# A change to a kernel

A Trainium2 kernel in Tile. Each change is traced through the code before it is run; then its result is given, and at the end why.

## The inputs

From the reference program:

~~~python
D_MODEL = 1024
BATCH = 1
SEQ = 512
DEPTH = 2
N_MIXERS = 2
RMS_EPS = 1e-6
GM_CHUNK = 128
GM_WIDTH = 2 * D_MODEL
GM_GROUPS = 8
GM_GROUP_DIM = GM_WIDTH // GM_GROUPS
RET_QK_DIM = 256
RET_HEADS = D_MODEL // RET_QK_DIM
RET_V_DIM = 2 * D_MODEL // RET_HEADS
RET_CHUNK = 128
ROPE_BASE = 10000.0
D_FF = 4 * D_MODEL
N_A = (DEPTH + 1) // 2
N_B = DEPTH // 2
kernel_name = "hybrid_gmlp_retention_trunk"
_drawn_inputs = setup_inputs
def setup_inputs(seed: int = 0) -> dict:
    key = jax.random.key(seed)
    ks = jax.random.split(key, 16)
    f32 = jnp.float32
    nrm = lambda k, shape, scale: jax.random.normal(k, shape, f32) * scale
    return {
        "x": nrm(ks[0], (BATCH, SEQ, D_MODEL), 1.0),
        "norm_mix_g": 1.0 + nrm(ks[1], (DEPTH, D_MODEL), 0.02),
        "norm_ffn_g": 1.0 + nrm(ks[2], (DEPTH, D_MODEL), 0.02),
        "a_w_in": nrm(ks[3], (N_A, D_MODEL, 2 * GM_WIDTH), D_MODEL ** -0.5),
        "a_b_in": nrm(ks[4], (N_A, 2 * GM_WIDTH), 0.02),
        "a_v_norm_g": 1.0 + nrm(ks[5], (N_A, GM_WIDTH), 0.02),
        "a_w_s": nrm(ks[6], (N_A, GM_GROUPS, GM_CHUNK, GM_CHUNK), GM_CHUNK ** -0.5),
        "a_b_s": 1.0 + nrm(ks[7], (N_A, GM_GROUPS, GM_CHUNK), 0.02),
        "a_w_out": nrm(ks[8], (N_A, GM_WIDTH, D_MODEL), GM_WIDTH ** -0.5),
        "b_w_in": nrm(ks[9], (N_B, D_MODEL, 2 * RET_HEADS * (RET_QK_DIM + RET_V_DIM)), D_MODEL ** -0.5),
        "b_head_norm_g": 1.0 + nrm(ks[10], (N_B, RET_HEADS * RET_V_DIM), 0.02),
        "b_w_out": nrm(ks[11], (N_B, RET_HEADS * RET_V_DIM, D_MODEL), (RET_HEADS * RET_V_DIM) ** -0.5),
        "mlp_w1": nrm(ks[12], (DEPTH, D_MODEL, D_FF), D_MODEL ** -0.5),
        "mlp_w2": nrm(ks[13], (DEPTH, D_FF, D_MODEL), D_FF ** -0.5),
        "final_norm_g": 1.0 + nrm(ks[14], (D_MODEL,), 0.02),
    }
def setup_inputs(seed=0):
    import zlib
    import numpy as np
    out = dict(_drawn_inputs(seed))
    spreads = {}
    factors = {'a_b_in': 2.947,
     'a_v_norm_g': 16.573,
     'a_b_s': 18.127,
     'b_head_norm_g': 147.601,
     'final_norm_g': 23.462,
     'norm_ffn_g': 4.578}
    for name, (base, spread) in spreads.items():
        noise = np.random.default_rng([zlib.crc32(name.encode()), seed]).standard_normal(out[name].shape)
        drawn = base * np.exp(spread * noise) if base else spread * noise
        out[name] = __import__('jax').numpy.asarray(drawn.astype(out[name].dtype))
    for name, factor in factors.items():
        out[name] = (out[name] * factor).astype(out[name].dtype)
    return out
~~~

## The kernel

This version passes the check below. Parts that the changes do not touch are left out, as marked.

~~~python
from contextlib import ExitStack
import numpy as np
import concourse.bass as bass
import concourse.tile as tile
from concourse import mybir
from concourse.masks import make_identity
from concourse._compat import with_exitstack
F32 = mybir.dt.float32
F32R = mybir.dt.float32r
I32 = mybir.dt.int32
AF = mybir.ActivationFunctionType
ALU = mybir.AluOpType
PSUM = bass.MemoryType.PSUM
P = 128
T = 512
D = 1024
KD = D // P
NT = T // P
FF = 4096
GW = 2048
H = 4
DK = 256
DV = 512
EPS = 1e-6
class Raw:
    def __init__(self, src, parts=1, adds=(), over=None):
        self.src, self.parts, self.tile, self.done = src, parts, None, 0
        self.adds, self.over, self.next, self.slot, self.split, self.uses = adds, over, None, None, 0, 0
        if over is not None:
            over.next = self
    def free(self):
        return self.split >= self.uses and (self.next is None or self.next.free())
class Piece:
    def __init__(self, raw, view, shape, raws=(), make=None, over=None):
        self.raws, self.view, self.shape = [raw, *raws], view, shape
        self.make, self.over = make, over
        self.src = self.hi = self.lo = None
def pieces_f(w, rows, cols):
    out = []
    for c in range(cols[0], cols[1], 256):
        raw = Raw(w[rows[0] : rows[1], c : c + 256].rearrange("(k p) n -> p k n", p=P))
        for i in range(2):
            out.append(Piece(raw, (slice(None), slice(None), slice(i * P, (i + 1) * P)), [P, 8, P]))
    return out
def pieces_t(w, rows, cols, parts=1):
    out = []
    for r in range(rows[0], rows[1], 512):
        raw = Raw(w[r : r + 512, cols[0] : cols[1]].rearrange("(k p) n -> p k n", p=P), parts)
        for i in range(2):
            out.append(Piece(raw, (slice(None), slice(2 * i, 2 * i + 2), slice(None)), [P, 2, 512]))
    return out
def pieces_o(w, rows, cols):
    out = []
    for c in range(cols[0], cols[1], 512):
        raw = Raw(w[rows[0] : rows[1], c : c + 512].rearrange("(k p) n -> p k n", p=P))
        for i in range(2):
            out.append(Piece(raw, (slice(None), slice(None), slice(i * 256, (i + 1) * 256)), [P, 4, 256]))
    return out
@with_exitstack
def trunk(ctx, tc, x, norm_mix_g, norm_ffn_g, a_w_in, a_b_in, a_v_norm_g, a_w_s, a_b_s, a_w_out,
          b_w_in, b_head_norm_g, b_w_out, mlp_w1, mlp_w2, final_norm_g, trig, decay, out):
    nc = tc.nc
# ... lines 63 to 69 stand in the diff
    extra = []
    def big(shape, dt, name):
        return bigp.tile(shape, dt, tag="big", name=name)
    def tmp(name, tag, bufs=2):
# ... lines 74 to 81 stand in the diff
        return psum.tile([P, 512], F32, tag="mis", name=name, bufs=2)
    def f32(ap):
        return ap.bitcast(F32)
    ident = keep.tile([P, P], F32, name="ident")
    onesr = keep.tile([P, P], F32R, name="onesr")
    rows = keep.tile([P, P], F32, name="rows")
    rows2 = keep.tile([16, P], F32, name="rows2")
    gT = keep.tile([P, 80], F32, name="gT")
    wide = keep.tile([P, D], F32, name="wide")
    rbc, r2bc = wide[:, 0:T], wide[:, T:D]
    r4 = keep.tile([P, NT], F32, name="r4")
    rh4 = keep.tile([P, NT], F32, name="rh4")
    ssqv = keep.tile([P, NT, 4], F32, name="ssqv")
    rs4 = keep.tile([P, NT], F32, name="rs4")
    ssf = keep.tile([P, NT, 2], F32, name="ssf")
    ms0 = keep.tile([P, NT], F32, name="ms0")
    mhalf = keep.tile([P, NT], F32, name="mhalf")
    keep.tile([P, 336], F32, name="fill")
    xT2 = [big([P, 4, T], F32, f"xT{b}") for b in range(2)]
    xT = [xT2[k // 4][:, k % 4, :] for k in range(KD)]
    hH, hL = [None] * KD, [None] * KD
    make_identity(nc, ident)
    nc.gpsimd.memset(rows, 1.0)
    nc.gpsimd.memset(mhalf, -0.5)
    vecs = [
        norm_mix_g.rearrange("l (k p) -> (l k) p", p=P),
        norm_ffn_g.rearrange("l (k p) -> (l k) p", p=P),
        a_v_norm_g.rearrange("l (k p) -> (l k) p", p=P),
        b_head_norm_g.rearrange("l (k p) -> (l k) p", p=P),
        a_b_in[0:1, 0:GW].rearrange("l (k p) -> (l k) p", p=P),
    ]
    nc.scalar.dma_start(out=rows2, in_=vecs[0])
    nc.scalar.activation(ssqv[:, 0, :], mhalf, AF.Gelu_apprx_tanh)
    nc.scalar.copy(out=onesr, in_=rows)
    MIX, FFN, VG, HG, BU = 0, 16, 32, 48, 64
    order, steps, raws, pending = [], [], [], []
    pos = {"raw": 0, "piece": 0, "low": 0, "done": 0}
    def load_part(r):
        s = r.src.shape[1] // r.parts
        i = r.done
        nc.sync.dma_start(out=r.tile[:, i * s : (i + 1) * s, :], in_=r.src[:, i * s : (i + 1) * s, :])
        r.done += 1
    def place(r):
        a, shape, name = raws.index(r), [P] + list(r.src.shape[1:]), f"raw{raws.index(r)}"
        if r.next is not None:
            return big(shape, F32, name)
        used = [x.slot for x in raws[:a] if x.slot is not None and not x.free()]
        if used.count("own") < 2:
            r.slot = "own"
            return wts.tile(shape, F32, tag="raw", name=name, bufs=2)
        for i, t in enumerate(extra):
# ... lines 133 to 136 left out
    def load_raws():
        while pos["raw"] < len(raws):
            r = raws[pos["raw"]]
            if r.over is not None:
                if r.over.split < r.over.uses:
                    return
                r.tile, r.done = r.over.tile, r.parts
            elif r.tile is None:
                t = place(r)
                if t is None:
                    return
                r.tile = t
            while r.done < r.parts:
                load_part(r)
            for src in r.adds:
                nc.gpsimd.dma_start(out=r.tile, in_=src, accum_op=ALU.add)
            pos["raw"] += 1
    def prep_tiles(i):
        p = order[i]
        p.hi = wts.tile(p.shape, F32R, tag="wH", name=f"wH{i}", bufs=4)
        p.lo = wts.tile(p.shape, F32R, tag="wL", name=f"wL{i}", bufs=3)
    def prep(upto, low=None):
        low = upto if low is None else low
        while pos["piece"] < min(upto, len(order)):
            p = order[pos["piece"]]
            if p.over is not None:
                lower(order.index(p.over) + 1)
            while any(raws.index(r) >= pos["raw"] for r in p.raws):
                load_raws()
                if any(raws.index(r) >= pos["raw"] for r in p.raws):
                    lower(pos["low"] + 1)
            prep_tiles(pos["piece"])
            p.src = p.make() if p.make else p.raws[0].tile[p.view]
            nc.scalar.copy(out=p.hi, in_=p.src)
            pos["piece"] += 1
        lower(low)
    def lower(low):
        while pos["low"] < min(low, len(order)):
            p = order[pos["low"]]
            nc.vector.tensor_sub(out=p.lo, in0=p.src, in1=f32(p.hi))
            for r in p.raws:
# ... lines 178 to 180 left out
    def launch(g):
        if next(g, "end") != "end":
            pending.append(g)
    def advance():
        for g in list(pending):
            if next(g, "end") == "end":
                pending.remove(g)
    def flush():
        while pending:
            advance()
# ... lines 191 to 193 left out
    def step(fn, *ps):
        for p in ps:
            order.append(p)
            raws.extend(r for r in p.raws if r not in raws)
            for r in p.raws:
                r.uses += 1
        steps.append((fn, ps))
    def do(fn):
        step(lambda: fn())
    def mm3(ps, ah, al, bh, bl, start, stop, resumed=False):
        for i, (a, b) in enumerate(((ah, bh), (ah, bl), (al, bh))):
            nc.tensor.matmul(ps, lhsT=a, rhs=b, start=start and i == 0, stop=stop and i == 2, skip_group_check=resumed)
    state = {}
    def norm_chunk(k, gcol):
        norm_split(k, gcol)
        squares(k, gcol)
    def fresh_h(k):
        if k % 4 == 0:
            for h, n in ((hH, "hH"), (hL, "hL")):
                t = big([P, 4, T], F32R, f"{n}{k}")
                h[k : k + 4] = [t[:, i, :] for i in range(4)]
    def norm_split(k, gcol):
        fresh_h(k)
        g = gT[:, gcol + k : gcol + k + 1]
        nc.vector.tensor_scalar_mul(hH[k], xT[k], g)
        nc.vector.scalar_tensor_tensor(out=hL[k], in0=xT[k], scalar=g, in1=f32(hH[k]), op0=ALU.mult, op1=ALU.subtract)
    def squares(k, gcol):
        if k == 0:
            state["ssq"] = tmp(f"ssq{gcol}", "ssq", 1)
            nc.scalar.activation(state["ssq"], xT[k], AF.Square)
        else:
            sq = tmp(f"sq{gcol}_{k}", "sq")
            nc.scalar.activation(sq, xT[k], AF.Square)
            nc.gpsimd.tensor_tensor(out=state["ssq"], in0=state["ssq"], in1=sq, op=ALU.add)
    def rsqrt(dst, a, n):
        nc.gpsimd.tensor_tensor(out=dst, in0=a, in1=mhalf[:, 0:n], op=ALU.pow)
    def over_tokens(v):
        return v.unsqueeze(2).broadcast_to([P, NT, P])
    def by_token(v):
        return v.rearrange("p (n j) -> p n j", j=P)
    diag_mask = ident.unsqueeze(1).broadcast_to([P, NT, P])
    def split(src, name, low=nc.vector):
        tag = "uz" if src.shape[1] == T else "small"
        hi, lo = [work.tile(list(src.shape), F32R, tag=tag, name=f"{name}_{i}", bufs=2) for i in range(2)]
        nc.scalar.copy(out=hi, in_=src)
        low.tensor_tensor(out=lo, in0=src, in1=f32(hi), op=ALU.subtract)
        return hi, lo
    def stats(ssq, dst, scale, name):
        hi, lo = split(ssq, f"st_{name}", nc.gpsimd)
        yield
        ps = mis(f"st_{name}")
        nc.tensor.matmul(ps, lhsT=onesr, rhs=hi, start=True, stop=False)
        nc.tensor.matmul(ps, lhsT=onesr, rhs=lo, start=False, stop=True)
# ... lines 247 to 256 left out
            dg = work.tile([P, T], F32R, tag="uz", name=f"dg{len(d)}_{name}", bufs=2)
# ... lines 258 to 260 left out
        ps = mis(f"bc_{name}")
        nc.tensor.matmul(ps, lhsT=onesr, rhs=d[0], start=True, stop=False)
        nc.tensor.matmul(ps, lhsT=onesr, rhs=d[1], start=False, stop=True)
        nc.scalar.copy(out=dst, in_=ps)
# ... lines 265 to 273 left out
    def mm_o(p, t, ps, bH, bL):
        ts = slice(t * P, (t + 1) * P)
        for k in range(4):
            mm3(ps, p.hi[:, k, ts], p.lo[:, k, ts], bH[:, k, :], bL[:, k, :], k == 0, k == 3)
    def feat(p, bufs, evac, name, behind=None, bank=acc):
        def run(p):
            ps = bank(name)
            mm_f(p, ps, *bufs(), range(8), 7)
            advance()
            refill()
            if behind:
                behind()
            launch(evac(ps))
        step(run, p)
    def feat_late(p, q, bufs, evacs, name, cut, behind=None):
# ... lines 289 to 301 left out
    def tokens(plist, bufs, evac, name, behind=None, last=None, banks=(acc,) * 4):
        accs = {}
        behind = behind or {}
        def one(i):
            def run(p):
                if i == 0:
                    for n in range(NT):
                        accs[n] = banks[n](f"{name}_{n}")
                aH, aL = bufs()
                for n in range(NT):
                    s = slice(n * P, (n + 1) * P)
                    for k in range(2):
                        kk = 2 * i + k
                        mm3(accs[n], aH[kk][:, s], aL[kk][:, s], p.hi[:, k, :], p.lo[:, k, :], kk == 0, kk == 7)
                advance()
                refill()
                if i in behind:
                    behind[i]()
                if i == 3:
                    for n in range(NT):
                        launch(evac(n, accs[n]))
            return run
# ... lines 324 to 327 left out
    def hs():
# ... lines 329 to 343 left out
        ps = mis(f"g_t{lo}")
        nc.tensor.transpose(ps[:, 0:n], src[0:n, :], ident[0:n, 0:n])
        nc.vector.tensor_copy(gT[:, lo:hi], ps[:, 0:n])
    def x_chunk(k, first=None):
        ps = (mis, acc)[k // 2 % 2](f"xt{k}")
# ... lines 349 to 402 left out
    def gate(f):
        j, c, g = f // 4, f % 4, f // 2
        ps = mis(f"sg{f}")
        for n in range(NT):
            nc.tensor.matmul(ps[:, n * P : (n + 1) * P], lhsT=v_raw[j][:, n, c * P : (c + 1) * P], rhs=bx["ws"][:, 1, g, :], start=True, stop=True)
        def gen():
            if c == 0:
                yH[j] = big([P, 4, T], F32R, f"yH{j}")
                yL[j] = big([P, 4, T], F32R, f"yL{j}")
            s = zt(f"sg{f}")
            nc.vector.scalar_tensor_tensor(
                out=s.rearrange("p (n t) -> p n t", t=P),
                in0=ps.rearrange("p (n t) -> p n t", t=P),
                scalar=gT[:, VG + f : VG + f + 1],
                in1=bx["bs"][:, g : g + 1, :].broadcast_to([P, NT, P]),
                op0=ALU.mult,
                op1=ALU.add,
            )
            nc.gpsimd.tensor_tensor(out=s, in0=s, in1=gu[j][:, c, :], op=ALU.mult)
            yield
            nc.scalar.copy(out=yH[j][:, c, :], in_=s)
            yield
            nc.vector.tensor_sub(out=yL[j][:, c, :], in0=s, in1=f32(yH[j][:, c, :]))
        launch(gen())
    def evac_x(gcol=None, scaled=False):
        def ev(i, ps):
            if scaled:
                t = tmp(f"xs{i}", "uz")
                nc.vector.tensor_mul(t, ps, r2bc)
                nc.vector.tensor_add(xT[i], xT[i], t)
            else:
                nc.vector.tensor_add(xT[i], xT[i], ps)
            if gcol is not None:
                norm_chunk(i, gcol)
        return ev
    def out_piece(p, i, h, name, gcol=None, between=None, behind=None, act=None, bank=acc, scaled=False):
        ev = evac_x(gcol, scaled)
        hi, lo = act or (yH, yL)
        def run(p):
            for t in range(2):
                ps = bank(f"{name}{h}_{i}{t}")
                mm_o(p, t, ps, hi[h], lo[h])
                if t == 1:
                    advance()
                    refill()
                    if behind:
                        behind()
                elif between:
                    between()
                ev(2 * i + t, ps)
        step(run, p)
    def nxt(g, times=1):
        return lambda: [next(g, None) for _ in range(times)]
    nrm = norm("mix0")
    vl = [pieces_t(win, (0, D), (GW + 512 * j, GW + 512 * (j + 1)), parts=4 if j == 0 else 1) for j in range(4)]
    accs0 = {}
    def two_chunks(i):
# ... lines 460 to 462 left out
        for k in (2 * i, 2 * i + 1):
            squares(k, MIX)
    def first_chunk(k):
        p = order[0]
        x_chunk(k, [lambda: nc.scalar.copy(out=p.hi[:, k, :], in_=p.raws[0].tile[:, k, :]),
                    lambda: nc.vector.tensor_sub(out=p.lo[:, k, :], in0=p.raws[0].tile[:, k, :], in1=f32(p.hi[:, k, :]))])
    def v0(i):
        def run(p):
            if i == 0:
                for n in range(NT):
                    accs0[n] = acc(f"v0_{n}")
            if i in (1, 2):
                two_chunks(i)
            for k in range(2):
                kk = 2 * i + k
                if i == 0 and k == 1:
                    two_chunks(0)
                if i == 3:
                    prep(5 + k)
                    if k == 0:
                        squares(6, MIX)
                        squares(7, MIX)
                    else:
                        next(nrm)
                wh, wl = p.hi[:, k, :], p.lo[:, k, :]
                for j, (h, w) in enumerate(((hH, wh), (hH, wl), (hL, wh))):
                    if kk == 0 and j == 1:
                        first_chunk(1)
                    for n in range(NT):
                        nc.tensor.matmul(accs0[n], lhsT=h[kk][:, n * P : (n + 1) * P], rhs=w, start=kk == 0 and j == 0, stop=kk == 7 and j == 2)
                if i == 2 and k == 0:
                    columns(rows, 16, 80)
            if i == 3:
                next(nrm)
                for n in range(NT):
                    launch(evac_v(0)(n, accs0[n]))
                next(nrm)
        return run
    for i, p in enumerate(vl[0]):
        step(v0(i), p)
    tokens(vl[1], hs, evac_v(1), "v1", banks=(acc, acc, mis, mis))
    tokens(vl[2], hs, evac_v(2), "v2", {0: nxt(nrm), 1: ws_prep})
    tokens(vl[3], hs, evac_v(3), "v3")
    ul = [pieces_f(win, (0, D), (512 * j, 512 * (j + 1))) for j in range(4)]
    ol = [pieces_o(a_w_out[0], (512 * j, 512 * (j + 1)), (0, D)) for j in range(4)]
    def U(j, i, f=None):
        feat(ul[j][i], hs, evac_u(4 * j + i), f"u{j}_{i}", (lambda: gate(f)) if f is not None else None)
    def O(j, i, f=None):
        out_piece(ol[j][i], i, j, "o", FFN if j == 3 else None, behind=(lambda: gate(f)) if f is not None else None)
    do(advance)
    U(0, 0)
    do(v_stats)
# ... lines 515 to 517 left out
    for i in range(4):
        U(1, i, i)
        if i == 1:
            do(lambda: v_scale(1))
    U(2, 0, 4)
    U(2, 1)
    do(lambda: v_scale(2))
# ... lines 525 to 530 left out
    do(advance)
    for i in range(4):
        O(1, i, 8 + i)
        if i == 2:
            do(lambda: v_scale(3))
    U(3, 2)
    U(3, 3, 12)
    for i in range(4):
        O(2, i, 13 + i if i < 3 else None)
    do(flush)
    for i in range(4):
        O(3, i)
    aH, aL, aF, tok = {}, {}, {}, {}
    def evac_n(l, q, i):
        def ev(ps):
            b = 2 * q + i // 4
            if i % 4 == 0:
                aF[b] = big([P, 4, T], F32, f"aF{l}{q}_{i}")
            a = aF[b][:, i % 4, :]
            if ("rbc", l) in state:
                r = zt(f"r{i}")
                nc.vector.scalar_tensor_tensor(out=r, in0=ps, scalar=0.0, in1=rbc, op0=ALU.max, op1=ALU.mult)
                nc.scalar.activation(a, r, AF.Square)
                return
            nc.scalar.activation(a, ps, AF.Relu)
            while ("rbc", l) not in state:
                yield
            nc.vector.tensor_mul(a, a, rbc)
            nc.scalar.activation(a, a, AF.Square)
            yield
        return ev
    def split_a(l, i):
        b = 6 + i // 4
        if i % 4 == 0:
            aH[b] = big([P, 4, T], F32R, f"aH{l}_{i}")
            aL[b] = big([P, 4, T], F32R, f"aL{l}_{i}")
        h, lo, a = aH[b][:, i % 4, :], aL[b][:, i % 4, :], aF[b][:, i % 4, :]
        nc.scalar.copy(out=h, in_=a)
# ... lines 569 to 643 stand in the diff
        do(lambda: extra.append(big([P, 2048], F32, f"more{l}")))
        feat_late(pl[0], pl[1], hs, (evac_n(l, 0, 0), evac_n(l, 0, 1)), f"up{l}0", 7)
        for i in range(2, 8):
# ... lines 647 to 653 stand in the diff
                if what == "p":
                    products[j]()
                    j += 1
                    if q == 2 and j == 7:
                        do(lambda: [split_a(l, i) for i in range(4, 8)])
                else:
                    feat(pl[i], hs, evac_n(l, q + 1, i), f"up{l}{q + 1}_{i}", bank=mis)
                    i += 1
                    if q == 2 and i == 8:
                        do(lambda: [split_a(l, i) for i in range(4)])
        do(lambda: extra.clear())
    def got_rbc(l, g):
        next(g, None)
        state["rbc", l] = True
    nrm_f0 = norm("ffn0")
    def tok0():
# ... lines 670 to 676 stand in the diff
            ps = mis(f"yt{i}")
            for n in range(NT):
                nc.tensor.transpose(ps[:, n * P : (n + 1) * P], tok[i // 4][:, n, (i % 4) * P : (i % 4 + 1) * P], ident)
            nc.vector.tensor_add(xT[i], xT[i], ps)
        def evac(i):
            return lambda ps: (ev(i, ps), iter(()))[1]
# ... lines 683 to 709 stand in the diff
        nc.vector.tensor_mul(m[1], pb, sin)
        nc.vector.tensor_mul(m[2], pb, cos)
        nc.gpsimd.tensor_tensor(out=m[0], in0=m[0], in1=m[1], op=ALU.subtract)
        nc.gpsimd.tensor_tensor(out=m[2], in0=m[2], in1=m[3], op=ALU.add)
        yield
        for i, mm in ((0, m[0]), (1, m[2])):
# ... lines 716 to 723 stand in the diff
            got = []
            def evac(ps, which=which, got=got):
# ... lines 726 to 732 stand in the diff
                vv[h] = (big([P, NT, DV], F32R, f"vvH{h}"), big([P, NT, DV], F32R, f"vvL{h}"))
            hi, lo = vv[h][0][:, n, :], vv[h][1][:, n, :]
            nc.scalar.activation(hi, ps, AF.Copy, scale=r4[:, n : n + 1])
            nc.vector.scalar_tensor_tensor(out=lo, in0=ps, scalar=r4[:, n : n + 1], in1=f32(hi), op0=ALU.mult, op1=ALU.subtract)
            return iter(())
        return ev
    def scores(h, j):
        if j == 0:
            pp[h] = (big([P, 1280], F32R, f"pH{h}"), big([P, 1280], F32R, f"pL{h}"))
        qh, ql = qk[h]
        n = T - j * P
        ps = mis(f"sc{h}{j}")
        js, iss = slice(j * P, (j + 1) * P), slice(j * P, T)
        for d in range(2):
            mm3(ps[:, :n], qh[:, 2 + d, js], ql[:, 2 + d, js], qh[:, d, iss], ql[:, d, iss], d == 0, d == 1)
# ... lines 748 to 761 stand in the diff
        cs = slice(c * P, (c + 1) * P)
        for j in range(NT):
            s = slice(POFF[j], POFF[j] + T - j * P)
            mm3(ps[:, j * P :], vhi[:, j, cs], vlo[:, j, cs], ph[:, s], pl[:, s], j == 0, j == NT - 1)
        def gen():
            o = oo[h][:, c, :]
            if c == 0:
                state["ssqh"] = tmp(f"ssqh{h}", "ssq", 1)
                nc.scalar.activation(state["ssqh"], ps, AF.Square)
            else:
# ... lines 772 to 778 stand in the diff
        launch(gen())
    def head_norm(h):
        yield from stats(state["ssqh"], rh4, 1.0 / DV, f"h{h}")
        yield from spread(rh4, r2bc, f"h{h}")
    def make_y(h, cs):
        if 0 in cs:
            yH[h] = big([P, 4, T], F32R, f"ryH{h}")
            yL[h] = big([P, 4, T], F32R, f"ryL{h}")
        def gen():
            for c in cs:
                nc.vector.tensor_mul(oo[h][:, c, :], oo[h][:, c, :], r2bc)
                nc.scalar.copy(out=yH[h][:, c, :], in_=oo[h][:, c, :])
            for c in cs:
                nc.vector.tensor_sub(out=yL[h][:, c, :], in0=oo[h][:, c, :], in1=f32(yH[h][:, c, :]))
            return
            yield
        launch(gen())
    def evac_g(h, c):
        def ev(ps):
            if c == 0:
                gt[h] = big([P, 4, T], F32, f"gt{h}")
            z = zt(f"gz{h}{c}")
            nc.vector.tensor_mul(z, ps, rbc)
            nc.scalar.activation(gt[h][:, c, :], z, AF.Silu)
            return iter(())
        return ev
    def v_unit(h, behind=None):
        tokens(pieces_t(bw, (0, D), (VW + h * DV, VW + (h + 1) * DV)), hs, evac_vv(h), f"vv{h}", behind)
    def g_unit(h, behind):
        pl = pieces_f(bw, (0, D), (GWT + h * DV, GWT + (h + 1) * DV))
        for i in range(4):
            feat(pl[i], hs, evac_g(h, i), f"g{h}_{i}", behind.get(i))
    def o_unit(h, gcol=None, behind=None):
        behind = behind or {}
        pl = pieces_o(b_w_out[0], (h * DV, (h + 1) * DV), (0, D))
        for i in range(4):
            out_piece(pl[i], i, h, "ro", gcol, between=behind.get((i, 0)), behind=behind.get(i))
    def each(fn, h):
        return {i: (lambda i=i: fn(h, i)) for i in range(4)}
# ... lines 818 to 838 stand in the diff
            tok[c] = big([P, NT, 512], F32, f"xtok{c}")
        ps = mis(f"tt{c}{n}")
        for k in range(4):
            nc.tensor.transpose(ps[:, k * P : (k + 1) * P], xT[4 * c + k][:, n * P : (n + 1) * P], ident)
        nc.scalar.copy(out=tok[c][:, n, :], in_=ps)
    nrm_f1 = norm("ffn1")
    def evac_last(c):
        def ev(n, ps):
            xv = tok[c][:, n, :]
            nc.vector.tensor_add(xv, xv, ps)
            nc.scalar.activation(tmp(f"fsq{c}{n}", "sq"), xv, AF.Square, accum_out=ssf[:, n, c : c + 1])
            if c == 0:
                nc.vector.tensor_scalar(out=ms0[:, n : n + 1], in0=ssf[:, n, 0:1], scalar1=1.0 / D, scalar2=EPS, op0=ALU.mult, op1=ALU.add)
                nc.gpsimd.tensor_tensor(out=xv, in0=xv, in1=wide[:, 0:512], op=ALU.mult)
            return iter(())
        return ev
    def finish(n):
# ... lines 856 to 862 stand in the diff
        nc.scalar.dma_start(out=out[0, n * P : (n + 1) * P, 0:512], in_=o[0])
    def ends(bufs, accs, evac, *ps):
        aH, aL = bufs()
        for n in range(NT):
            s = slice(n * P, (n + 1) * P)
            for i, p in enumerate(ps):
                for k in range(2):
                    kk = 4 + 2 * i + k
                    mm3(accs[n], aH[kk][:, s], aL[kk][:, s], p.hi[:, k, :], p.lo[:, k, :], False, kk == 7)
            launch(evac(n, accs[n]))
            finish(n)
    tt = {2: [(0, 0), (0, 1)], 3: [(0, 2)], 4: [(0, 3)], 5: [(1, 0)], 6: [(1, 1)], 7: [(1, 2), (1, 3)]}
    norms = {2: nxt(nrm_f1), 3: nxt(nrm_f1), 4: nxt(nrm_f1), 5: lambda: got_rbc(1, nrm_f1)}
    def behind_up0(i):
        for a in tt[i]:
            to_tokens(*a)
        if i in norms:
            norms[i]()
    def load_gain():
        nc.sync.dma_start(out=wide, in_=final_norm_g.partition_broadcast(P))
    dense(1, {i: (lambda i=i: behind_up0(i)) for i in tt})
    do(load_gain)
    do(flush)
    for c in range(2):
        tokens(pieces_t(mlp_w2[1], (3072, 4096), (512 * c, 512 * (c + 1))), last_acts, evac_last(c), f"dt{c}", last=ends if c == 1 else None)
    for h in range(2):
        load_x(0, h)
        raws[0].tile = raws[0].tile or place(raws[0])
        load_part(raws[0])
    load_x(1)
    load_part(raws[0])
    load_part(raws[0])
# ... lines 895 to 900 left out
    def warm_up(n):
        warm = mis("warm")
        for _ in range(n):
# ... lines 904 to 909 left out
    pos["piece"] = pos["low"] = raws[0].split = 1
    for fn, ps in steps:
# ... lines 912 to 914 left out
    flush()
_INS = ["x", "norm_mix_g", "norm_ffn_g", "a_w_in", "a_b_in", "a_v_norm_g", "a_w_s", "a_b_s", "a_w_out",
        "b_w_in", "b_head_norm_g", "b_w_out", "mlp_w1", "mlp_w2", "final_norm_g"]
_OUTS = [((1, T, D), "float32")]
def _tables():
# ... lines 920 to 923 left out
    ang = (np.arange(T, dtype=f)[:, None] * inv[None, :]).astype(np.float64)
    trig = np.stack([np.cos(ang).T, np.sin(ang).T], axis=1).astype(f)
    lg = np.log((f(1.0) - f(2.0) ** (f(-5.0) - np.arange(H, dtype=f))).astype(f)).astype(np.float64)
    diff = np.arange(T)[None, :] - np.arange(P)[:, None]
    dec = np.where(diff[None] >= 0, np.exp(lg[:, None, None] * np.maximum(diff, 0)[None]), 0.0)
    dec = (dec * DK**-0.5).astype(f).transpose(1, 0, 2)
    return np.ascontiguousarray(trig), np.ascontiguousarray(dec)
def kernel(**inputs):
# ... lines 932 to 936 left out
    trig, dec = _tables()
    given = [(n, inputs[n]) for n in _INS] + [("trig", trig), ("decay", dec)]
    for name, a in given:
        a = np.ascontiguousarray(a)
        arrays[f"in_{name}_dram"] = a
        args.append(nc.dram_tensor(f"in_{name}_dram", a.shape, mybir.dt.from_np(a.dtype), kind="ExternalInput").ap())
    for i, (shape, dtype) in enumerate(_OUTS):
        dt = mybir.dt.from_np(np.dtype(dtype))
        args.append(nc.dram_tensor(f"out_{i}_dram", shape, dt, kind="ExternalOutput").ap())
# ... lines 946 to 948 left out
    got = tuple(r.results[0][f"out_{i}_dram"] for i in range(len(_OUTS)))
    return got[0]
~~~

## The check

Each version is built for the chip and then run in the instruction-level simulator with its race detector on. The run must end, and the outputs must be finite and agree with the reference within bounds. A version can fail by a data race, a semaphore race, a deadlock, NaN or inf, wrong values, a read of memory that it has not written, or a refusal by the build. The simulator fills memory that was never written with NaN and refuses most reads of bytes that still belong to an earlier tile. Tile gives a tile its slot at its first write; tiles of one tag take their slots in the order in which the code first writes them, while other ready work may be reordered; a deadlock over slots is found when the kernel is built.

## Change 1, to the kernel above

~~~diff
--- before.py
+++ after.py
@@ -63,7 +63,7 @@
     ctx.enter_context(tc.manual_schedule())
     keep = ctx.enter_context(tc.tile_pool(name="keep", bufs=1))
     wts = ctx.enter_context(tc.tile_pool(name="wts", bufs=3))
-    bigp = ctx.enter_context(tc.tile_pool(name="bigp", bufs=16))
+    bigp = ctx.enter_context(tc.tile_pool(name="bigp", bufs=17))
     work = ctx.enter_context(tc.tile_pool(name="work", bufs=2))
     psum = ctx.enter_context(tc.tile_pool(name="psum", bufs=6, space=PSUM))
     LOOK = 3
@@ -74,8 +74,6 @@
         return work.tile([P, T], F32, tag=tag, name=name, bufs=bufs)
     def zt(name):
         return tmp(name, "z", 4)
-    def z2t(name):
-        return tmp(name, "z2", 4)
     def acc(name):
         return psum.tile([P, 512], F32, tag="acc", name=name, bufs=6)
     def mis(name):
@@ -569,75 +567,119 @@
         nc.vector.tensor_sub(out=lo, in0=a, in1=f32(h))
     def last_acts():
         return tuple([d[j][:, c, :] for j in (6, 7) for c in range(4)] for d in (aH, aL))
-    def seven(l, q):
-        w = mlp_w2[l]
+    def seven(w, row, col, a, dst, name, plan=range(7), behind={}):
         def part(i, j):
-            r, c = 1024 * q + 512 * i, 512 * j
+            r, c = row + 512 * i, col + 512 * j
             return w[r : r + 512, c : c + 512].rearrange("(k p) n -> p k n", p=P)
         t1 = Raw(part(0, 0), adds=[part(0, 1)])
         t2 = Raw(part(1, 1), adds=[part(1, 1)], over=t1)
         t4 = Raw(part(1, 0), adds=[part(1, 0)], over=t2)
         wraws = [Raw(part(0, 0)), t1, Raw(part(1, 0)), t2, Raw(part(1, 1)), Raw(part(0, 1), adds=[part(1, 1)]), t4]
         pl = [[Piece(r, (slice(None), slice(2 * i, 2 * i + 2), slice(None)), [P, 2, 512]) for i in range(2)] for r in wraws]
-        lo_t, hi_t = slice(0, T // 2), slice(T // 2, T)
-        sums, parts, banks = {}, {}, {}
-        def block(h, ts, c):
-            return aF[2 * q + h][:, 2 * c : 2 * c + 2, ts]
-        def half(v):
-            return v.rearrange("p (k t) -> p k t", t=T // 2)
-        def make(s):
-            def src(c):
-                if s in (0, 2, 6):
-                    return block(*((0, lo_t), None, (1, lo_t), None, None, None, (1, hi_t))[s], c)
-                if s == 1:
-                    sums["s", c] = half(tmp(f"sa{l}{q}{c}", "uz"))
-                    nc.vector.tensor_sub(out=sums["s", c], in0=block(0, hi_t, c), in1=block(1, hi_t, c))
-                elif s == 3:
-                    nc.vector.tensor_sub(out=sums["s", c], in0=sums["s", c], in1=block(0, lo_t, c))
-                elif s == 4:
-                    nc.vector.tensor_add(out=sums["s", c], in0=sums["s", c], in1=block(1, lo_t, c))
-                else:
-                    sums["d", c] = half(tmp(f"sd{l}{q}{c}", "sq"))
-                    nc.vector.tensor_sub(out=sums["d", c], in0=block(0, lo_t, c), in1=block(0, hi_t, c))
-                    return sums["d", c]
-                return sums["s", c]
-            sp = parts[s] = big([P, 2, 4, T // 2], F32R, f"sp{l}{q}{s}")
-            for c in range(2):
-                v = src(c)
-                hi, lo = sp[:, 0, 2 * c : 2 * c + 2, :], sp[:, 1, 2 * c : 2 * c + 2, :]
-                nc.scalar.copy(out=hi, in_=v)
-                nc.vector.tensor_sub(out=lo, in0=v, in1=f32(hi))
+        parts, banks = {}, {}
         BANK = "acbacaa"
         FIRST = (0, 1, 2)
         OUT = [((0, 0), ALU.add), ((1, 1), ALU.add), ((0, 0), ALU.add), ((0, 1), ALU.subtract), ((0, 1), ALU.add), ((1, 1), ALU.subtract), ((1, 0), ALU.add)]
-        PLAN = (0, 1, 2, 3, 5, 4, 6) if q == 2 else range(7)
         def one(s, i):
-            after = dict(zip(PLAN, PLAN[1:])).get(s)
+            then = dict(zip(plan, plan[1:])).get(s)
             def run(p):
                 bk = BANK[s]
                 if i == 0 and s in FIRST:
-                    banks[bk] = [acc(f"sm{l}{q}{bk}{t}") for t in range(2)]
-                sp = parts[s]
+                    banks[bk] = [acc(f"sm{name}{bk}{t}") for t in range(2)]
                 for t in range(2):
-                    ts = slice(t * P, (t + 1) * P)
                     for k in range(2):
                         kk = 2 * i + k
-                        mm3(banks[bk][t], sp[:, 0, kk, ts], sp[:, 1, kk, ts], p.hi[:, k, :], p.lo[:, k, :], s in FIRST and kk == 0, kk == 3, True)
+                        mm3(banks[bk][t], *parts[s](kk, t), p.hi[:, k, :], p.lo[:, k, :], s in FIRST and kk == 0, kk == 3, True)
                 advance()
                 refill()
-                if i == 0 and after is not None:
-                    make(after)
+                if i == 0 and then is not None:
+                    parts[then] = a(then)
+                if (s, i) in behind:
+                    behind[s, i]()
                 if i == 1:
                     (m, n), op = OUT[s]
                     for t in range(2):
-                        v = tok[n][:, 2 * m + t, :]
+                        v = dst[n][:, 2 * m + t, :]
                         if (n, m) in fresh:
                             nc.scalar.activation(v, banks[bk][t], AF.Copy, scale=1.0 if op == ALU.add else -1.0)
                         else:
                             nc.vector.tensor_tensor(out=v, in0=v, in1=banks[bk][t], op=op)
                     fresh.discard((n, m))
             return run
-        return (lambda: make(0)), [lambda s=s: [step(one(s, i), pl[s][i]) for i in range(2)] for s in PLAN]
+        def begin():
+            parts[plan[0]] = a(plan[0])
+        return t1, begin, [lambda s=s: [step(one(s, i), pl[s][i]) for i in range(2)] for s in plan]
+    lo_t, hi_t = slice(0, T // 2), slice(T // 2, T)
+    def half(v):
+        return v.rearrange("p (k t) -> p k t", t=T // 2)
+    def side_split(sp):
+        return lambda k, t: tuple(sp[:, j, k, t * P : (t + 1) * P] for j in range(2))
+    def side_acts(b, name):
+        sums = {}
+        def block(h, ts, c):
+            return aF[b + h][:, 2 * c : 2 * c + 2, ts]
+        def src(s, c):
+            if s in (0, 2, 6):
+                return block(*((0, lo_t), None, (1, lo_t), None, None, None, (1, hi_t))[s], c)
+            if s == 1:
+                sums["s", c] = half(tmp(f"sa{name}{c}", "uz"))
+                nc.vector.tensor_sub(out=sums["s", c], in0=block(0, hi_t, c), in1=block(1, hi_t, c))
+            elif s == 3:
+                nc.vector.tensor_sub(out=sums["s", c], in0=sums["s", c], in1=block(0, lo_t, c))
+            elif s == 4:
+                nc.vector.tensor_add(out=sums["s", c], in0=sums["s", c], in1=block(1, lo_t, c))
+            else:
+                sums["d", c] = half(tmp(f"sd{name}{c}", "sq"))
+                nc.vector.tensor_sub(out=sums["d", c], in0=block(0, lo_t, c), in1=block(0, hi_t, c))
+                return sums["d", c]
+            return sums["s", c]
+        def make(s):
+            sp = big([P, 2, 4, T // 2], F32R, f"sp{name}{s}")
+            for c in range(2):
+                v = src(s, c)
+                hi, lo = sp[:, 0, 2 * c : 2 * c + 2, :], sp[:, 1, 2 * c : 2 * c + 2, :]
+                nc.scalar.copy(out=hi, in_=v)
+                nc.vector.tensor_sub(out=lo, in0=v, in1=f32(hi))
+            return side_split(sp)
+        return make
+    def side_h(gcol, name):
+        sums = {}
+        def g(k):
+            return gT[:, gcol + k : gcol + k + 1]
+        def scaled(c, k0, ts):
+            t = half(tmp(f"sg{name}{c}", "sq"))
+            for i in range(2):
+                k = k0 + 2 * c + i
+                nc.scalar.activation(t[:, i, :], xT[k][:, ts], AF.Copy, scale=g(k))
+            return t
+        def combine(out, c, k0, ts, t):
+            for i in range(2):
+                k = k0 + 2 * c + i
+                nc.vector.scalar_tensor_tensor(out=out[:, i, :], in0=xT[k][:, ts], scalar=g(k), in1=t[:, i, :], op0=ALU.mult, op1=ALU.subtract)
+        def make(s):
+            if s in (0, 2, 6):
+                k0, t0 = ((0, 0), None, (4, 0), None, None, None, (4, 2))[s]
+                return lambda k, t: tuple(v[k0 + k][:, (t0 + t) * P : (t0 + t + 1) * P] for v in (hH, hL))
+            sp = big([P, 2, 4, T // 2], F32R, f"sp{name}{s}")
+            for c in range(2):
+                hi, lo = sp[:, 0, 2 * c : 2 * c + 2, :], sp[:, 1, 2 * c : 2 * c + 2, :]
+                if s == 1:
+                    v = sums[c] = half(tmp(f"sa{name}{c}", "uz"))
+                    combine(v, c, 0, hi_t, scaled(c, 4, hi_t))
+                elif s == 5:
+                    v = scaled(c, 0, hi_t)
+                    combine(v, c, 0, lo_t, v)
+                else:
+                    v = sums[c]
+                    combine(v, c, 0 if s == 3 else 4, lo_t, v)
+                if s == 3:
+                    nc.scalar.activation(hi, v, AF.Copy, scale=-1.0)
+                    nc.vector.scalar_tensor_tensor(out=lo, in0=v, scalar=-1.0, in1=f32(hi), op0=ALU.mult, op1=ALU.subtract)
+                else:
+                    nc.scalar.copy(out=hi, in_=v)
+                    nc.vector.tensor_sub(out=lo, in0=v, in1=f32(hi))
+            return side_split(sp)
+        return make
     fresh = set()
     def dense(l, hooks):
         pl = pieces_f(mlp_w1[l], (0, D), (0, 1024))
@@ -647,7 +689,7 @@
             feat(pl[i], hs, evac_n(l, 0, i), f"up{l}0_{i}", hooks.get(i))
         for q in range(3):
             pl = pieces_f(mlp_w1[l], (0, D), (1024 * (q + 1), 1024 * (q + 2)))
-            first, products = seven(l, q)
+            _, first, products = seven(mlp_w2[l], 1024 * q, 0, side_acts(2 * q, f"{l}{q}"), tok, f"{l}{q}", (0, 1, 2, 3, 5, 4, 6) if q == 2 else range(7))
             do(first)
             i = j = 0
             for what in "upupupupuupuupp" if q == 2 else "upupupupupupupu":
@@ -670,7 +712,7 @@
         for c in range(2):
             tok[c] = big([P, NT, 512], F32, f"ytok{c}")
         fresh.update((n, m) for n in range(2) for m in range(2))
-    def down_last(gcol):
+    def down_last(gcol, ahead):
         pl = pieces_f(mlp_w2[0], (3072, 4096), (0, D))
         ev = evac_x(gcol)
         def back(i):
@@ -683,27 +725,43 @@
         feat_late(pl[0], pl[1], last_acts, (evac(0), evac(1)), "dn0", 4, lambda: (back(0), back(1)))
         for i in range(2, 8):
             feat(pl[i], last_acts, evac(i), f"dn0_{i}", lambda i=i: back(i))
+            if i in ahead:
+                ahead[i]()
     do(tok0)
     dense(0, {2: nxt(nrm_f0), 3: nxt(nrm_f0), 4: nxt(nrm_f0), 5: lambda: got_rbc(0, nrm_f0)})
-    do(lambda: (flush(), load_b()))
-    down_last(MIX + 8)
+    do(flush)
     bw = b_w_in[0]
     QW, KW, VW, GWT = 0, H * DK, 2 * H * DK, 2 * H * DK + H * DV
+    vF, hooks = {}, {}
+    t1, begin_v, vprod = seven(bw, 0, VW, side_h(MIX + 8, "v"), vF, "v", (0, 1, 2, 3, 5, 4, 6), hooks)
+    down_last(MIX + 8, {4: lambda: raws.append(t1)})
     nrm1 = norm("mix1")
     tab, qk, vv, pp, oo, gt = {}, {}, {}, {}, {}, {}
     POFF = [0, 512, 896, 1152]
     def load_b():
-        tab["t"] = big([P, 4, T], F32, "trg")
-        nc.sync.dma_start(out=tab["t"][:, 0:2, :], in_=trig)
-        tab["d"] = big([P, H, T], F32, "dec")
-        nc.sync.dma_start(out=tab["d"], in_=decay)
+        tab["t"] = big([P, 4, T], F32, "tab")
+        tab["raw"] = [zt(f"trg{i}") for i in range(2)]
+        for i in range(2):
+            nc.sync.dma_start(out=tab["raw"][i], in_=trig[:, i, :])
+        load_decay(0)
+    def load_decay(h):
+        nc.sync.dma_start(out=tab["t"][:, 2:4, :], in_=decay[:, h : h + 2, :])
     def trig_scaled():
         for i in range(2):
-            nc.vector.tensor_mul(tab["t"][:, 2 + i, :], tab["t"][:, i, :], rbc)
+            nc.vector.tensor_mul(tab["t"][:, i, :], tab["raw"][i], rbc)
+    def split_v(h, ns):
+        if 0 in ns:
+            vv[h] = [big([P, NT, DV], F32R, f"vv{n}{h}") for n in "HL"]
+        for n in ns:
+            hi, lo, v = vv[h][0][:, n, :], vv[h][1][:, n, :], vF[h][:, n, :]
+            nc.scalar.activation(hi, v, AF.Copy, scale=r4[:, n : n + 1])
+            nc.vector.scalar_tensor_tensor(out=lo, in0=v, scalar=r4[:, n : n + 1], in1=f32(hi), op0=ALU.mult, op1=ALU.subtract)
     def rope(h, which, pa, pb):
-        cos, sin = tab["t"][:, 2, :], tab["t"][:, 3, :]
+        cos, sin = tab["t"][:, 0, :], tab["t"][:, 1, :]
         if which == 0:
             qk[h] = (big([P, 4, T], F32R, f"qkH{h}"), big([P, 4, T], F32R, f"qkL{h}"))
+        while "tab" not in state:
+            yield
         m = [zt(f"m{h}{which}{i}") for i in range(4)]
         nc.vector.tensor_mul(m[0], pa, cos)
         nc.vector.tensor_mul(m[3], pa, sin)
@@ -716,8 +774,8 @@
             hi, lo = qk[h][0][:, 2 * which + i, :], qk[h][1][:, 2 * which + i, :]
             nc.scalar.copy(out=hi, in_=mm)
             nc.vector.tensor_sub(out=lo, in0=mm, in1=f32(hi))
-    def qk_unit(h, behind=None):
-        behind = behind or {}
+    def qk_pieces(h, behind, banks=acc):
+        out = []
         for which in range(2):
             c0 = (QW, KW)[which] + h * DK
             pl = pieces_f(bw, (0, D), (c0, c0 + DK))
@@ -726,7 +784,12 @@
                 got.append(ps)
                 return rope(h, which, *got) if len(got) == 2 else iter(())
             for i in range(2):
-                feat(pl[i], hs, evac, f"qk{h}{which}{i}", behind.get(2 * which + i))
+                n = 2 * which + i
+                out.append(lambda p=pl[i], evac=evac, n=n, bank=(acc, banks)[which]: feat(p, hs, evac, f"qk{h}{n}", behind.get(n), bank))
+        return out
+    def qk_unit(h, behind={}):
+        for p in qk_pieces(h, behind):
+            p()
     def evac_vv(h):
         def ev(n, ps):
             if n == 0:
@@ -748,14 +811,14 @@
         def gen():
             pm = tmp(f"pm{h}{j}", "sq")
             hi, lo = pp[h][0][:, POFF[j] : POFF[j] + n], pp[h][1][:, POFF[j] : POFF[j] + n]
-            nc.vector.tensor_mul(pm[:, :n], ps[:, :n], tab["d"][:, h, :n])
+            nc.vector.tensor_mul(pm[:, :n], ps[:, :n], tab["t"][:, 2 + h % 2, :n])
             nc.scalar.copy(out=hi, in_=pm[:, :n])
             yield
             nc.vector.tensor_sub(out=lo, in0=pm[:, :n], in1=f32(hi))
         launch(gen())
     def av(h, c):
         if c == 0:
-            oo[h] = big([P, 4, T], F32, f"o{h}")
+            oo[h] = gt[h] if h < 3 else big([P, 4, T], F32, f"o{h}")
         vhi, vlo = vv[h]
         ph, pl = pp[h]
         ps = mis(f"av{h}{c}")
@@ -772,7 +835,11 @@
                 sq = tmp(f"sqh{h}{c}", "sq")
                 nc.scalar.activation(sq, ps, AF.Square)
                 nc.gpsimd.tensor_tensor(out=state["ssqh"], in0=state["ssqh"], in1=sq, op=ALU.add)
-            nc.scalar.activation(o, ps, AF.Copy, scale=gT[:, HG + 4 * h + c : HG + 4 * h + c + 1])
+            gain = gT[:, HG + 4 * h + c : HG + 4 * h + c + 1]
+            if h < 3:
+                nc.vector.scalar_tensor_tensor(out=o, in0=ps, scalar=gain, in1=o, op0=ALU.mult, op1=ALU.mult)
+                return
+            nc.scalar.activation(o, ps, AF.Copy, scale=gain)
             yield
             yield
             nc.vector.tensor_mul(o, o, gt[h][:, c, :])
@@ -818,21 +885,47 @@
     def finish_head(h):
         g = head_norm(h)
         return {0: nxt(g, 3), (2, 0): nxt(g), 2: lambda: make_y(h, (0, 1)), 3: lambda: make_y(h, (2, 3))}
-    v_unit(0, {0: nxt(nrm1), 1: nxt(nrm1, 2), 3: nxt(nrm1)})
-    do(trig_scaled)
-    qk_unit(0)
-    g_unit(0, each(scores, 0))
-    qk_unit(1, each(av, 0))
-    hn0, sc1 = head_norm(0), each(scores, 1)
-    fin = {0: nxt(hn0), 1: nxt(hn0, 2), 2: lambda: (next(hn0, None), make_y(0, (0, 1))), 3: lambda: make_y(0, (2, 3))}
-    v_unit(1, {i: (lambda i=i: (sc1[i](), fin[i]())) for i in range(4)})
-    g_unit(1, each(av, 1))
+    def both(*fns):
+        return lambda: [f() for f in fns]
+    def with_scores(h, of):
+        hn, sc = head_norm(of), each(scores, h)
+        fin = {0: nxt(hn), 1: nxt(hn, 2), 2: both(nxt(hn), lambda: make_y(of, (0, 1))), 3: lambda: make_y(of, (2, 3))}
+        return {i: both(sc[i], fin[i]) for i in range(4)}
+    def begin_values():
+        extra.append(big([P, 2048], F32, "morev"))
+        fresh.update((n, m) for n in range(2) for m in range(2))
+        for n in range(2):
+            vF[n] = big([P, NT, DV], F32, f"vF{n}")
+        load_b()
+        begin_v()
+    def norm_ready():
+        next(nrm1, None)
+        trig_scaled()
+        state["tab"] = True
+    hooks.update({(0, 0): nxt(nrm1), (1, 0): norm_ready})
+    do(begin_values)
+    turns = qk_pieces(0, {0: nxt(nrm1, 2)}, mis) + qk_pieces(1, {}, mis)
+    vprod[0]()
+    turns[0]()
+    for p, t in zip(vprod[1:], turns[1:]):
+        t()
+        p()
+    turns[7]()
+    do(lambda: extra.clear())
+    sc = each(scores, 0)
+    g_unit(0, {0: sc[0], 1: both(sc[1], lambda: split_v(0, (0, 1))), 2: both(sc[2], lambda: split_v(0, (2, 3))), 3: sc[3]})
+    g_unit(1, each(av, 0))
+    vs = with_scores(1, 0)
+    v_unit(2, {0: vs[0], 1: both(vs[1], lambda: split_v(1, (0, 1))), 2: both(lambda: split_v(1, (2, 3)), vs[2]), 3: vs[3]})
+    do(lambda: load_decay(2))
+    g_unit(2, each(av, 1))
     o_unit(0, behind=finish_head(1))
-    for h in (2, 3):
-        qk_unit(h)
-        v_unit(h, each(scores, h))
-        g_unit(h, each(av, h))
-        o_unit(h - 1, behind=finish_head(h))
+    qk_unit(2)
+    o_unit(1, behind=each(scores, 2))
+    qk_unit(3, each(av, 2))
+    v_unit(3, with_scores(3, 2))
+    g_unit(3, each(av, 3))
+    o_unit(2, behind=finish_head(3))
     o_unit(H - 1, gcol=FFN + 8)
     def to_tokens(c, n):
         if n == 0:
@@ -856,7 +949,7 @@
         a, y = [work.tile([P, 1], F32, tag=f"f{i}", name=f"f{i}_{n}", bufs=2) for i in "ay"]
         nc.vector.scalar_tensor_tensor(out=a, in0=ssf[:, n, 1:2], scalar=1.0 / D, in1=ms0[:, n : n + 1], op0=ALU.mult, op1=ALU.add)
         rsqrt(y, a, 1)
-        o = [zt(f"out0{n}"), z2t(f"out1{n}")]
+        o = [zt(f"out{i}{n}") for i in range(2)]
         nc.vector.scalar_tensor_tensor(out=o[1], in0=tok[1][:, n, :], scalar=y, in1=wide[:, 512:D], op0=ALU.mult, op1=ALU.mult)
         nc.sync.dma_start(out=out[0, n * P : (n + 1) * P, 512:1024], in_=o[1])
         nc.scalar.activation(o[0], tok[0][:, n, :], AF.Copy, scale=y)
~~~

### Trace

1. Hunks in order.
 - `bigp` goes from 16 to 17 bufs; `z2t` is deleted.
 - `seven` takes weight, row, col, operand maker, destination, plan and hooks; it returns `t1, begin, products`.
 - `side_acts` holds the old operand code. `side_h` is new, with tags `uz`, `sq` and `big`.
 - `down_last` gets `ahead`, which queues `t1` early.
 - `load_b`, `trig_scaled` and `rope` use one `tab` tile plus two `z` tiles; `rope` yields until `"tab"` is in `state`.
 - `split_v`, `qk_pieces`, `oo[h] = gt[h]` for h < 3, and a new order of units.
 - `finish` puts both output tiles in `z`.

2. Is there room? A `big` slot is 4·512·4 = 8192 bytes. Tag `z2` held 4 tiles of 2048 bytes, 8192 in all. One is added and the other removed, so the total is unchanged and this closes.

3. Is the `side_h` algebra right?
 - s=1 gives g·x(0,hi) − g·x(4,hi), as block(0,hi) − block(1,hi) did.
 - s=3 computes v = g·x(0,lo) − v, the negative of the old sum, and writes hi and lo with scale −1.0.
 - s=4 computes g·x(4,lo) − v, and v is already negated, so it adds as before.
 - s=5 gives (0,lo) − (0,hi).
 - s=0, 2 and 6 read `hH`/`hL` at k0 = 0, 4, 4 and t0 = 0, 0, 2.
 All seven match `side_acts`. The scalar column is MIX+8 = 8..15, inside `gT`. Values are sound.

4. Are the PSUM banks enough? Product 0 takes two `acc` banks, `turns[0]` and `turns[1]` one each, and product 1 takes two: six. Product 2 needs two more, which are the banks that `rope(0, 0)` reads. That rope proceeds at product 1, i=1, once `"tab"` is set. So product 2 waits on `rope`, and `rope` on `norm_ready`. That is fine provided `nrm1` completes.

5. Does `nrm1` get its turns before `trig_scaled`? The calls are (0,0) one, `turns[0]` two, (1,0) one, the same four as the removed `v_unit(0, ...)` hooks. In trace order `rbc` precedes its reader. The body of `norm` is left out. Its helpers print `split`, where `tag = "uz" if src.shape[1] == T`, and `spread`, where `dg` has `tag="uz"`, `bufs=2`.

6. Who holds tag `uz` at that time? It has 2 slots. In product 0, i=0, `run` executes:
 - `if i == 0 and then is not None: parts[then] = a(then)`, with plan (0, 1, ...), so `make(1)`;
 - only afterwards `if (s, i) in behind: behind[s, i]()`, the first `nxt(nrm1)`.
 `make(1)` does `v = sums[c] = half(tmp(f"sa{name}{c}", "uz"))` for c = 0 and 1, each written by `combine`. Both `uz` slots are now `sav0` and `sav1`.

7. How long do they live? `make(3)` at product 2 i=0 reads and rewrites `sums[c]`. `make(4)` runs at product 5 i=0, since the plan is 0,1,2,3,5,4,6. It rewrites them again, then reads them with `nc.scalar.copy(out=hi, in_=v)` and `tensor_sub`. The two slots free only there.

8. What does `nrm1` need meanwhile? The norm statistics over `state["ssq"]`, shape [P, 512], go through `stats`, whose `split` makes two `uz` tiles. The broadcast into `rbc` goes through `spread`, whose `dg` tiles are `uz` too. These are first written after `sav0` and `sav1` in code order, at the hook and at `turns[0]`. They need slots that `make(4)` has yet to free.

9. Could `nrm1` have passed its `uz` stage earlier? `nrm1 = norm("mix1")` only makes the generator. No hook in `down_last` calls it, and `begin_values` calls `load_b` and `begin_v`; `begin_v` for s=0 returns the lambda over `hH`/`hL` and allocates nothing. So the first call is the one after `make(1)`.

10. Can the cycle open if other work goes first?
 - In engine order, the ScalarE copy of `split` into its `uz` hi tile stands before the ScalarE copies of `make(4)`. `tc.manual_schedule()` keeps each engine's instructions in the written order, so ScalarE cannot reach the copies of `make(4)`, which the release of `sav0` needs.
 - Even with reordering, `qk[0]` tiles are first written by `rope(0, 0)` at the advance of `turns[2]`, before `spv3` in product 2. Both are tag `big`, so `spv3` follows `qk[0]`. `rope` reads `tab["t"]` scaled by `rbc`, which needs `nrm1`, which needs `uz`.
 - The chain is `uz` slot → `make(4)` → `make(3)` writing `spv3` → `qk[0]` → `rbc` → `nrm1` → `uz` slot. Step 4 adds a second path: product 2's banks wait on the same rope.

11. Did the old use avoid this? In `dense` the four norm calls sit in hooks 2 to 5 of the first up pieces, and `do(first)` with the products comes later. The `sa` tiles therefore took `uz` after the norm had let go. The new hooks place the norm inside the tiles' lifetime.

12. Remaining place: `big` slots in `g_unit(0)`. At i=1 the tiles include xT 2, h 4, tab 1, vF 2, qk 4, pp 2, gt 1, vv 2, at least 18 against 17. `vvL0` must wait for `qk[0]`, which ends with `scores(0, 3)`. TensorE may reach that if the weight pieces are prepared ahead, but the refill lines are left out, so this stays open. The peak in `v_unit(2)` at i=2 is 17, since `split_v(1, (2, 3))` ends `vF[1]` before `make_y`.

13. `oo[h] = gt[h]`: the in-place `scalar_tensor_tensor` takes one PSUM tensor and one SBUF tensor, which is legal, and `gt[h]` is filled by the g unit before `av`. In `load_decay(2)`, heads 2 and 3 replace 0 and 1 after the scores of head 1 have been emitted, and Tile orders the overwrite. Both close.

14. Weighing: the cycle over the two `uz` slots is met first, in product 0 of the value products, and holds on every order of the printed code. The possible `big` shortage comes later and is less certain. The forecast is a slot deadlock found at build.

Verdict before the run: it deadlocks (chance of passing: 8 in 100).

### Result

The version deadlocked.

~~~text
DeadlockException: Deadlock detected!
Tile st_mix1_0_4526 (needed by I-4528, InstTensorCopy from kernel.py::236) is waiting for a slot of tag 'uz' of pool 'work' (bufs=2); all of that tag's slots are held by sav0_4510, sav1_4518.
If the tiles on a line above must be live at the same time, raise bufs= for their tag or give some of them another tag.
  line 1039, in kernel: with _tile.TileContext(nc) as tc:
~~~

## Trying a fix

Steps 6 to 10 found this: `sav0_4510` and `sav1_4518` hold both `uz` slots until `make(4)`, and `st_mix1_0_4526`, needed by I-4528, is `split`'s tile inside `nrm1`. The sums need storage outside `uz`; `big` has room. Step 12's shortage is also mended.

~~~diff
--- before.py
+++ after.py
@@ -665,5 +665,7 @@
                 hi, lo = sp[:, 0, 2 * c : 2 * c + 2, :], sp[:, 1, 2 * c : 2 * c + 2, :]
                 if s == 1:
-                    v = sums[c] = half(tmp(f"sa{name}{c}", "uz"))
+                    if c == 0:
+                        sums["pair"] = big([P, 2, 2, T // 2], F32, f"sa{name}")
+                    v = sums[c] = sums["pair"][:, c, :, :]
                     combine(v, c, 0, hi_t, scaled(c, 4, hi_t))
                 elif s == 5:
@@ -914,5 +916,5 @@
     do(lambda: extra.clear())
     sc = each(scores, 0)
-    g_unit(0, {0: sc[0], 1: both(sc[1], lambda: split_v(0, (0, 1))), 2: both(sc[2], lambda: split_v(0, (2, 3))), 3: sc[3]})
+    g_unit(0, {0: sc[0], 1: sc[1], 2: sc[2], 3: both(sc[3], lambda: split_v(0, range(NT)))})
     g_unit(1, each(av, 0))
     vs = with_scores(1, 0)
~~~

`uz` is free for `nrm1`. Before `make(4)`, `big` holds xT 2, h 4, tab, vF 2, `morev`, `t1`, qk 2, the sums and two `sp`: 16 of 17. The sums end before `qk[1]` starts. In `g_unit(0)`, `split_v` now follows `scores(0, 3)`, which frees two qk slots for `vv[0]`. The total space is unchanged. Left-out refill and norm lines may hide a second deadlock or wrong values; passing remains more likely. Chance of passing: 72 in 100.

The patched version passed the check.

The run confirms that moving the two sums from `uz` to `big` cures the slot cycle for the check; the patched version was not run on a chip. The sums now occupy a `big` slot until `make(4)`. The `split_v` hunk was not tested alone: whether step 12's count would have blocked rests on left-out refill lines, so that hunk is a precaution.

## Why change 1 failed

Under "The check", a tile takes its slot at its first write, and tiles of one tag are first written in code order. When all slots of a tag are held, at least one holder must therefore be releasable without the result of the tile that waits next. Before the change, the turns of `nrm1` sat in the hooks of `v_unit(0, ...)`, where no `sa` tile was live and the unit's own lines wrote nothing to `uz`.

On a chip. The build stops while the instructions are being ordered, so no program exists and nothing reaches a chip.

The trace in hindsight. The forecast of a slot deadlock was right, and steps 6 to 10 decided it. Steps 5 and 8 rest on the left-out body of `norm`; the message confirms that its statistics reach `split`. Step 12's count of 18 `big` tiles against 17 slots was left open, and the runs do not settle it: the failing build stopped earlier, and the patched version moves `split_v` behind `scores(0, 3)`. The second path of step 4, the `acc` banks waiting on `rope`, still stands in the patched version and closes once the norm can finish.

To carry over. When a generator's turns are moved between steps that hold long-lived temporaries, list every tag that its helpers write, and check that enough of the holders in each tag's slots can be released without the generator's own result for its tiles to get their slots.
